# A change to a kernel

A Trainium2 kernel in raw Bass. Each change is traced through the code before it is run; then its result is given, and at the end why.

## The inputs

From the reference program:

~~~python
D_MODEL = 1024
BATCH = 1
SEQ = 512
DEPTH = 2
CHUNK = 64
N_A_LAYERS = DEPTH // 2
N_B_LAYERS = DEPTH - N_A_LAYERS
MLA_HEADS = 8
Q_LORA = 384
KV_LORA = 256
NOPE_DIM = 128
ROPE_DIM = 64
V_DIM = 128
ROPE_THETA = 10000.0
Q_BLOCK = 128
B_HEADS = 16
B_HEAD_DIM = 64
LEFT_CHUNKS = 8
BAND = (LEFT_CHUNKS + 1) * CHUNK
MAX_REL = 256
REL_TABLE = MAX_REL + CHUNK
D_FF = -(-8 * D_MODEL // (3 * 256)) * 256
EPS = 1e-6
DEPTH_2 = 1
N_HEADS = 8
HEAD_DIM = 64
N_KV_GROUPS = 2
HEADS_PER_GROUP = N_HEADS // N_KV_GROUPS
ATTN_WIDTH = N_HEADS * HEAD_DIM
KV_WIDTH = N_KV_GROUPS * HEAD_DIM
CMP_BLOCK = 32
CMP_STRIDE = 16
CMP_HIDDEN = 128
SEL_BLOCK = 64
SEL_TOP = 16
WINDOW = 512
Q_CHUNK = 64
FORCE_BONUS = 1.0e4
NEG_INF = -1.0e30
CONV_CH = 512
CONV_WIDTH = 31
FFN_DIM = 2816
FFN_CONV_WIDTH = 3
NORM_EPS = 1e-6
IN_SIZES = (ATTN_WIDTH, KV_WIDTH, KV_WIDTH, KV_WIDTH, KV_WIDTH, KV_WIDTH, KV_WIDTH,
            3 * N_HEADS, 2 * CONV_CH, 2 * D_MODEL)
N_IN = sum(IN_SIZES)
def setup_inputs(seed=0):
    out = dict(first_inputs(seed))
    for name, value in second_inputs(seed + 1).items():
        if name != "x":
            out[name + "_2"] = value
    return out
def setup_inputs(seed=0):
    import zlib
    import numpy as np
    out = dict(_drawn_inputs(seed))
    spreads = {}
    factors = {'norm1_g_2': 4.783,
     'cmp_pe_k_2': 8.0,
     'cmp_pe_v_2': 7.585,
     'cmp_k_w1_2': 5.377,
     'cmp_k_w2_2': 5.47,
     'conv_dw_b_2': 8.0,
     'conv_ln_g_2': 5.845,
     'conv_ln_b_2': 22.098,
     'norm2_g_2': 2.827,
     'ffn_dw_b_2': 7.447}
    for name, (base, spread) in spreads.items():
        noise = np.random.default_rng([zlib.crc32(name.encode()), seed]).standard_normal(out[name].shape)
        drawn = base * np.exp(spread * noise) if base else spread * noise
        out[name] = __import__('jax').numpy.asarray(drawn.astype(out[name].dtype))
    for name, factor in factors.items():
        out[name] = (out[name] * factor).astype(out[name].dtype)
    return out
~~~

## The kernel

This version passes the check below. Parts that the changes do not touch are left out, as marked.

~~~python
import numpy as np
import concourse.bass as bass
from concourse import mybir
from concourse.alu_op_type import AluOpType as ALU
F32 = mybir.dt.float32
F32R = mybir.dt.float32r
I32 = mybir.dt.int32
ACT = mybir.ActivationFunctionType
AX = mybir.AxisListType
P = 128
T = 512
D = 1024
KD = D // P
FF = 2816
KF = FF // P
QL, KVL = 384, 256
HEADS_A, NOPE, ROPE = 8, 128, 64
PAIRS_B = 8
PAIRS_C = 4
QT = T // P
EPS = 1e-6
# ... lines 22 to 27 left out
HUGE = 3.0e38
# ... lines 29 to 31 left out
    at = 0
# ... lines 33 to 37 left out
def weight_units(w):
    def tile(name, m, ks):
        return [(name, k, [(m * P, (m + 1) * P)]) for k in range(ks)]
    def ffn_units(gate, up, down):
        for j in range(KF):
            yield tile(gate, j, KD)
            yield tile(up, j, KD)
        for half in range(2):
            for kk in range(KF // 2):
# ... lines 47 to 56 stand in the diff
            kn = lambda h: [("mla_ukv", k, [(h * 256, h * 256 + 128)]) for k in range(2)]
            v = lambda h: [("mla_ukv", k, [(h * 256 + 128, h * 256 + 256)]) for k in range(2)]
            qr = [("mla_uq", k, [(h * 192 + 128, h * 192 + 192) for h in (h0, h1)]) for k in range(3)]
            yield q(h0) + q(h1)
            yield qr + kn(h0)
            yield kn(h1) + v(h0) + v(h1)
        for m in range(KD):
            yield tile("mla_o", m, KD)
        yield from ffn_units("gate0", "up0", "down0")
        for p in range(PAIRS_B):
            yield tile("kv", KD + p, KD)
            yield tile("kv", p, KD)
# ... lines 69 to 105 left out
    stream = np.zeros((n, P, KD * P), np.float32)
# ... lines 107 to 109 left out
    return stream
def column_map(items):
    at, where = 0, {}
    for name, n in items:
        where[name] = (at, n)
        at += n
    return where, at
GAINS = [("pre0", 8), ("post0", 8), ("fpre0", 8), ("fpost0", 8), ("gq", 3), ("gkv", 2), ("kvsrc", 8),
         ("pre1", 8), ("post1", 8), ("fpre1", 8), ("fpost1", 8), ("norm1", 8), ("norm2", 8), ("final", 8),
# ... lines 119 to 126 stand in the diff
    def put(name, a):
        at, n = CONST_AT[name]
        c[:, at:at + n] = np.asarray(a, np.float32).reshape(P, n)
    q = np.arange(P)[:, None]
    j = np.arange(T)[None, :]
    put("ident", np.eye(P))
    put("ones", np.ones((P, P)))
    put("eps", np.full(P, EPS))
    put("maskA", np.where((q < CHUNK) & (j >= T - CHUNK), MASKED, 0.0))
    dist = q + (T - P) - j
# ... lines 137 to 147 left out
class Signal:
    def __init__(self, nc, name, unit=1):
        self.sem, self.unit, self.value, self.after, self.known = nc.alloc_semaphore(name), unit, 0, {}, False
    def done(self, *keys):
        self.value += self.unit
        for key in keys:
            self.after[key] = self.value
        return self.sem, self.unit
    def at(self, key):
        return self.sem, self.after[key] if self.known else 1
    def again(self):
        self.value, self.known = 0, True
class Count:
    def wait_ge(self, sem, value):
        return self
    def then_inc(self, sem, value):
        return self
# ... lines 165 to 168 left out
def build(nc, x_in, pos_in, stream, gains_in, consts_in, rel_in, w1_in, out):
    n_units = weight_units(None)[0]
    KB = 1024
    def sb(name, shape, offset, dt=F32):
        return nc.alloc_sbuf_tensor_at(name, shape, dt, offset=offset)
    X = 16512
    HH, HL = X + 16 * KB, X + 32 * KB
    WR = X + 48 * KB
    Y = WR + 24 * KB
# ... lines 178 to 180 left out
    hh = sb("hh", [P, KD, T], HH, F32R)
    hl = sb("hl", [P, KD, T], HL, F32R)
    raw = [sb(f"raw{j}", [P, 1024], WR + 4 * KB * j) for j in range(2)]
# ... lines 184 to 191 left out
    cqh = sb("cqh", [P, 5, T], R2, F32R)
    cql = sb("cql", [P, 5, T], R2 + 10 * KB, F32R)
    krope = sb("krope", [P, T], R2 + 20 * KB)
    cosT = sb("cosT", [P, T], R2 + 22 * KB)
    sinT = sb("sinT", [P, T], R2 + 24 * KB)
    probsA = [sb(f"probsA{j}", [P, 1280], R2 + 26 * KB + 5 * KB * j) for j in range(2)]
    swapA = sb("swapA", [P, T], R2 + 36 * KB)
    maskA = sb("maskA", [P, T], R2 + 38 * KB)
# ... lines 200 to 223 left out
    probsC = [sb("probsC0", [P, 1280], C + 4 * KB), sb("probsC1", [P, 1280], R4)]
    kcz = sb("kcz", [P, 2, 2, 32], C + 14 * KB)
    zpad = [sb(f"zpad{j}", [P, TAPS - 1 + T], (Y, R4)[j]) for j in range(2)]
    zc = sb("zc", [P, 4, T], Y + 4 * KB)
# ... lines 228 to 239 stand in the diff
    vcb = [sb(f"vcb{g}", [64, P], Y + 13 * KB + 512 * g) for g in range(2)]
    hid = [sb(f"hid{j}", [P, 64], C3 + 896 + 256 * j) for j in range(2)]
    rel = sb("rel", [16, 640], Y)
    assert C3 + 896 + 512 <= 229344
    bias_dram = nc.dram_tensor("bias_scratch", (16, P, T), F32, kind="Internal").ap()
    rel_dram = nc.dram_tensor("rel_scratch", (16, 640), F32, kind="Internal").ap()
    bank = [nc.alloc_psum_tensor(f"bank{j}", [P, T], F32) for j in range(8)]
    def cc(name, a=0, n=None):
        o, w = CONST_AT[name]
        return cst[:, o + a:o + a + (w if n is None else n)]
    def gg(name, k=0, n=1):
# ... lines 251 to 258 stand in the diff
    w1_got = [Signal(nc, f"w1_loaded{j}", 16) for j in range(2)]
    out_put = Signal(nc, "out_stored", 16)
    w_hi, w_lo = Signal(nc, "weight_high"), Signal(nc, "weight_low")
    proj, summed = Signal(nc, "projected"), Signal(nc, "summed")
    scored, turned, mixed = Signal(nc, "scored"), Signal(nc, "transposed"), Signal(nc, "mixed")
# ... lines 264 to 273 stand in the diff
    slot, before, last_in = [], [], {}
    for u in range(n_units):
        own = [(n, i) for n in FIRST for i, d in enumerate(((-4, 0), (-3, 1), (3,))) if u - FIRST[n] in d]
        if own:
            j = own[0]
            at = R + KB * OWN_AT[j[0]][j[1]]
            slot.append(slot[last_in[j]] if j in last_in else
                        (sb(f"own_hi{u}", [P, 1024], at, F32R), sb(f"own_lo{u}", [P, 1024], at + 4 * KB, F32R)))
        else:
            j = min((0, 1), key=lambda i: last_in.get(i, -1))
            slot.append((whi[j], wlo[j]))
        before.append(last_in.get(j))
        last_in[j] = u
    def own_slot_free(e, u):
        for n, b in FIRST.items():
            i = {-4: 1, -3: 3, 3: 5}.get(u - b)
            if i is not None and n in ("B", "C"):
                e.wait_ge(*proj.at(("unit", b - 11 + i)))
            elif i is not None and n == "F1":
# ... lines 293 to 301 stand in the diff
        turn["act"] += 1
        if u >= n_units:
            return
        e.wait_ge(*raw_in[u % 2].at(u))
        if before[u] is not None:
            e.wait_ge(*proj.at(("unit", before[u])))
# ... lines 308 to 330 stand in the diff
    ORDER = (0, 2, 1, 3)
    PO = {0: 0, 1: 128, 2: 384, 3: 768}
    GROUPS = ((0, (0, 2)), (1, (1,)), (2, (3,)))
    def W(t):
        return (t + 1) * P
    def pe_scores(e, g, n, pieces):
        b, tiles = GROUPS[g]
        for t in tiles:
            for i, (qf, kf) in enumerate(pieces):
                mm = e.matmul(bank[b][:, SPOT[t][1]:SPOT[t][1] + W(t)], qf[:, t * P:(t + 1) * P], kf[:, 0:W(t)],
                              start=i == 0, stop=i == len(pieces) - 1)
        mm.then_inc(*scored.done((n, g)))
    def dve_min(e, n, t, pb, st, bias, scale):
        b, c = SPOT[t]
        e.tensor_tensor_reduce(out=pb[:, PO[t]:PO[t] + W(t)], in0=bank[b][:, c:c + W(t)], in1=bias[:, T - W(t):T],
                               scale=-scale, scalar=HUGE, op0=ALU.add, op1=ALU.min,
                               accum_out=stat[:, st + t:st + t + 1]).then_inc(*stats.done((n, "min", t)))
    def dve_mins(e, n, pb, st, bias, scale):
        e.wait_ge(*scored.at((n, 0)))
        dve_min(e, n, 0, pb, st, bias, scale)
        dve_min(e, n, 2, pb, st, bias, scale)
        e.wait_ge(*scored.at((n, 1)))
        dve_min(e, n, 1, pb, st, bias, scale)
        e.wait_ge(*scored.at((n, 2)))
        dve_min(e, n, 3, pb, st, bias, scale)
    def act_exp(e, n, pb, st, order=ORDER):
        for t in order:
            r = pb[:, PO[t]:PO[t] + W(t)]
            e.wait_ge(*stats.at((n, "min", t)))
            e.activation(r, r, ACT.Exp, scale=-1.0, bias=stat[:, st + t:st + t + 1],
                         accum_out=stat[:, st + 4 + t:st + 5 + t]).then_inc(*expd.done((n, t)))
    def dve_normalise(e, n, pb, st, gate=None, order=ORDER):
        r = stat[:, st + 8:st + 12]
        e.wait_ge(*expd.at((n, order[-1])))
        e.reciprocal(r, stat[:, st + 4:st + 8]).then_inc(*stats.done((n, "inv")))
        e.wait_ge(*stats.at((n, "inv")))
        if gate is not None:
            e.tensor_tensor(r, r, gate, ALU.mult).then_inc(*stats.done((n, "gated")))
            e.wait_ge(*stats.at((n, "gated")))
        for t in order:
            v = pb[:, PO[t]:PO[t] + W(t)]
            e.tensor_scalar(v, v, stat[:, st + 8 + t:st + 9 + t], None, ALU.mult).then_inc(*normed.done((n, t)))
# ... lines 373 to 386 left out
    def act_spread(e, n, tiles, banks=(5, 6)):
        for t in tiles:
            b = turn_bank("turn_act", banks)
            e.wait_ge(*turned.at((n, t)))
            e.activation(PT[:, 0:t + 1, t * P:(t + 1) * P], bank[b][:, 0:W(t)].rearrange("p (k c) -> p k c", c=P),
                         ACT.Copy).then_inc(*spread.done((n, t)))
# ... lines 393 to 398 left out
    def pe_token_major(e, n, src, banks=(5, 6)):
# ... lines 400 to 407 left out
    def act_token_major(e, n, dst, banks=(5, 6)):
        b = turn_bank("turn_act", banks)
        e.wait_ge(*turned.at(n))
        e.activation(dst[:, :, :], bank[b][:, :].rearrange("p (k c) -> p k c", c=P), ACT.Copy).then_inc(*spread.done(n))
    def dve_scale(e, bk, r, dst, key):
        e.tensor_tensor(dst, bank[bk][:, :], r[:, :], ALU.mult).then_inc(*evicted.done(key))
    def act_square(e, dst, src, key):
        e.activation(dst[:, :], src, ACT.Square).then_inc(*squared.done(key))
    def pe_sum(e, bk, src, first, last, key):
        e.matmul(bank[bk][:, :], ones, src, start=first, stop=last).then_inc(*summed.done(key))
    def dve_mean(e, r, bk, n, key):
        e.wait_ge(*summed.at(key))
        e.tensor_scalar(r[:, :], bank[bk][:, :], 1.0 / n, EPS, ALU.mult, ALU.add).then_inc(*stats.done((key, "mean")))
    def act_root(e, r, key):
        e.wait_ge(*stats.at((key, "mean")))
        e.activation(r[:, :], r[:, :], ACT.Sqrt).then_inc(*made.done((key, "root")))
    def dve_inverse(e, r, key):
        e.wait_ge(*made.at((key, "root")))
        e.reciprocal(r[:, :], r[:, :]).then_inc(*stats.done((key, "inv")))
    def dve_low(e, lo, src, gain, hi, key):
        e.wait_ge(*high.at(key))
        e.scalar_tensor_tensor(lo, src, gain, hi.bitcast(F32), ALU.mult, ALU.subtract).then_inc(*low.done(key))
    TWO_PI = 2 * np.pi
    c1 = float(np.float32(6.28125))
    c2 = float(np.float32(np.round((TWO_PI - c1) * 2 ** 21) / 2 ** 21))
# ... lines 433 to 446 stand in the diff
        elif n in (3, 10):
            op = e.tensor_scalar(kk_[:, :], kk_[:, :], MAGIC, None, ALU.add)
# ... lines 449 to 560 stand in the diff
        for a in range(4):
            b = a ^ 1
            e.activation(swapA[32 * a:32 * a + 32, :], src[32 * b:32 * b + 32, :], ACT.Copy).then_inc(*made.done((key, "swap", a)))
    def rope_dve(e, key, src, dst):
        e.wait_ge(*made.at((key, "swap", 3)))
        e.tensor_tensor(swapA[:, :], swapA[:, :], sinT[:, :], ALU.mult).then_inc(*formed.done((key, "sin")))
        e.tensor_tensor(src[:, :], src[:, :], cosT[:, :], ALU.mult).then_inc(*formed.done((key, "cos")))
        e.wait_ge(*formed.at((key, "cos")))
        e.tensor_tensor(dst[:, :], src[:, :], swapA[:, :], ALU.add).then_inc(*formed.done(key))
    UNIT_A = (("q0", 0, 3, 0), ("q1", 0, 3, 1)), (("qr", 0, 3, 0), ("k0", 3, 2, 1)), (("k1", 3, 2, 0), ("v0", 3, 2, 1), ("v1", 3, 2, 0))
    BEFORE_A = {"q0": "v1", "q1": "v0", "qr": "q0", "k0": "q1", "k1": "qr", "v0": "k0", "v1": "k1"}
    def mla_output_pe(e, u, at, p, which, i):
        name, c0, n, j = UNIT_A[which][i]
# ... lines 574 to 579 stand in the diff
                e.wait_ge(*spread.at((BEFORE_A[name], p - 1)))
        else:
            e.wait_ge(*evicted.at((BEFORE_A[name], p)))
        for k in range(n):
            mm = product(e, u, at + k, bank[5 + j][:, :], cqh[:, c0 + k, :], cql[:, c0 + k, :], k == 0, k == n - 1)
        mm.then_inc(*(proj.done((name, p), ("unit", u)) if i == len(UNIT_A[which]) - 1 else proj.done((name, p))))
        return at + n
    def mla_unit_pe(e, which, p, outputs=(0, 1, 2), u=None, at=0):
        u = next_unit(e) if u is None else u
        for i in outputs:
            if i < len(UNIT_A[which]):
                at = mla_output_pe(e, u, at, p, which, i)
        return u, at
    def mla_values_pe(e, p, i):
        src = (vtmpB, tmp[7])[i]
# ... lines 595 to 605 left out
    def mla_rope_act(e, p):
        e.wait_ge(*evicted.at(("qr", p)))
        e.wait_ge(*formed.at(("rope", p - 1) if p else "rope_k"))
# ... lines 609 to 611 left out
    def mla_evict_dve(e, p, name):
        e.wait_ge(*proj.at((name, p)))
        if name == "q0" and p >= 2:
            e.wait_ge(*scored.at((("A", p - 2), 1, 3)))
# ... lines 616 to 621 left out
    def mla_scores_pe(e, p):
        b = p % 2
        e.wait_ge(*formed.at(("rope", p)))
        for part, rotary in enumerate((((0, 0), (1, 0), (0, 2), (1, 2)), ((0, 1), (1, 1), (0, 3), (1, 3)))):
# ... lines 626 to 636 left out
            for h, t in sorted(rotary, key=lambda ht: (ht[1] == 3, ht)):
                bk, c = SPOT_A[h, t]
                e.matmul(bank[bk][:, c:c + W(t)], qn[b][h][:, t * P:(t + 1) * P], kn[b][h][:, 0:W(t)],
                         start=False, stop=True, skip_group_check=True).then_inc(*scored.done((("A", p), h, t)))
    def mla_mins_dve(e, p):
        if p:
            e.wait_ge(*turned.at((("A", p - 1), 1, 2)))
        else:
            e.wait_ge(*mask_got.at(0))
        for h, t in ((0, 0), (0, 2), (1, 0), (1, 2), (0, 1), (1, 1), (0, 3), (1, 3)):
# ... lines 647 to 650 left out
            e.wait_ge(*scored.at((("A", p), h, t if t else 2)))
            e.tensor_tensor_reduce(out=pb[:, PO[t]:PO[t] + W(t)], in0=bank[bk][:, c:c + W(t)], in1=maskA[:, T - W(t):T],
                                   scale=-SCALE_A, scalar=HUGE, op0=ALU.add, op1=ALU.min,
                                   accum_out=stat[:, st + t:st + t + 1]).then_inc(*stats.done(((("A", p), h), "min", t)))
    def mla_exp_act(e, p):
        for h in range(2):
            if p:
                e.wait_ge(*stats.at(((("A", p - 1), h), "inv")))
        for h, t in ((0, 0), (0, 2), (1, 0), (1, 2), (0, 1), (1, 1), (0, 3), (1, 3)):
            st, r = 16 * h, probsA[h][:, PO[t]:PO[t] + W(t)]
            e.wait_ge(*stats.at(((("A", p), h), "min", t)))
            e.activation(r, r, ACT.Exp, scale=-1.0, bias=stat[:, st + t:st + t + 1],
                         accum_out=stat[:, st + 4 + t:st + 5 + t]).then_inc(*expd.done(((("A", p), h), t)))
    def mla_transposes_pe(e, p, h):
        if h == 0:
            e.wait_ge(*stats.at(((("A", p), 1), "min", 3)))
        for i, parts in enumerate(TURNED):
            if (h, i) == (1, 2):
                e.wait_ge(*spread.at((("A", p), 0, 2)))
            for k, c in parts:
                bk = (2 * h, 2 * h + 1, 4)[i]
                for t in range(k, QT):
                    e.wait_ge(*normed.at(((("A", p), h), t)))
                    mm = e.transpose(bank[bk][:, c + (t - k) * P:c + (t - k + 1) * P],
                                     probsA[h][:, PO[t] + k * P:PO[t] + (k + 1) * P], ident)
            mm.then_inc(*turned.done((("A", p), h, i)))
    def mla_spread_act(e, p, h):
        for i, (at, w) in enumerate(((0, 512), (512, 512), (1024, 256))):
            e.wait_ge(*turned.at((("A", p), h, i)))
            e.activation(PTB[h][:, at:at + w], bank[(2 * h, 2 * h + 1, 4)[i]][:, 0:w], ACT.Copy)\
                .then_inc(*spread.done((("A", p), h, i)))
    MIXED_IN = (7, 1)
    def mla_times_v_pe(e, p, h):
# ... lines 684 to 690 stand in the diff
        mm.then_inc(*mixed.done(("A", p, h)))
    def mla_out_act(e, p, h):
        e.wait_ge(*mixed.at(("A", p, h)))
        e.activation(oh[:, 2 * p + h, :], bank[MIXED_IN[h]][:, :], ACT.Copy).then_inc(*high.done(("A", p, h)))
    def mla_out_dve(e, p, h):
        e.wait_ge(*high.at(("A", p, h)))
# ... lines 697 to 704 stand in the diff
            more = p + 1 < NA
            mla_scores_pe(e, p)
            if more:
                mla_unit_pe(e, 0, p + 1)
                mla_unit_pe(e, 1, p + 1)
            mla_transposes_pe(e, p, 0)
            if more:
                u, at = mla_unit_pe(e, 2, p + 1, (0,))
            mla_transposes_pe(e, p, 1)
            if more:
                mla_unit_pe(e, 2, p + 1, (1, 2), u, at)
            mla_times_v_pe(e, p, 0)
            if more:
                mla_values_pe(e, p + 1, 0)
# ... lines 719 to 730 stand in the diff
        shifted = bass.AP(tensor=rel_dram.tensor, offset=P - 1, ap=[[640, 16], [-1, P], [1, T]])
        e.dma_start(bias_dram, shifted).then_inc(*bias_put.done(0))
        for p in range(NA):
            more = p + 1 < NA
# ... lines 735 to 739 left out
            if more:
                mla_rope_act(e, p + 1)
                round_unit(e)
            mla_spread_act(e, p, 0)
            mla_spread_act(e, p, 1)
            if more:
                round_unit(e)
            mla_out_act(e, p, 0)
            if more:
# ... lines 749 to 763 stand in the diff
            mla_evict_dve(e, 0, name)
        for p in range(NA):
            more = p + 1 < NA
# ... lines 767 to 783 left out
        for _ in range(n):
            e.matmul(bank[bk][:, 0:P], ones, ident, start=True, stop=True)
    def token_sums_pe(e, bk, src, first, last):
        for t in range(QT):
            mm = e.matmul(bank[bk][:, t:t + 1], src[:, t * P:(t + 1) * P], ones[:, 0:1], start=first and t == 0,
                          stop=last and t == QT - 1, skip_group_check=True)
        return mm
    def spread_tokens_pe(e, bk, key, col):
        e.wait_ge(*stats.at((key, "tokens")))
        for t in range(QT):
            mm = e.matmul(bank[bk][:, t * P:(t + 1) * P], stat[:, col + t:col + t + 1].to_broadcast([P, P]), ident,
                          start=True, stop=True)
        mm.then_inc(*summed.done((key, "inverse")))
    def add_square(e, key, m, through):
        e.wait_ge(*squared.at((key, m)))
        if m > 1:
            e.wait_ge(*formed.at((key, "sq", m - 1)))
        e.tensor_tensor(tmp[7][:, :], tmp[7][:, :], through[m % len(through)][:, :], ALU.add).then_inc(*formed.done((key, "sq", m)))
    def square_tile(e, key, m, src, through):
        if m > len(through):
            e.wait_ge(*formed.at((key, "sq", m - len(through))))
        act_square(e, through[m % len(through)] if m else tmp[7], src, (key, m))
    def token_root_pe(e, key, spare, sums):
        fill_clock(e, 2, spare)
        e.wait_ge(*formed.at((key, "sq", KD - 2)))
# ... lines 809 to 887 left out
    def join_act(e, key, gain, through, second=None, both=True):
# ... lines 889 to 895 left out
    def join_root_act(e, key, both=True):
# ... lines 897 to 910 left out
    def join_dve(e, key, before, post, gain, through, second=None):
# ... lines 912 to 963 left out
    def ffn_act(e, key, conv):
        for j in range(KF):
            if j >= (1 if conv else 3):
                round_unit(e)
            if conv:
                for r, part in enumerate(("gate", "up")):
# ... lines 970 to 974 left out
                    e.activation(bank[4 + r][:, :], tmp[2 + r][:, :], ACT.Identity, scale=gg("fdw", (r * KF + j) * 3 + 2),
                                 bias=gg("fdwb", r * KF + j)).then_inc(*made.done((key, part, j)))
# ... lines 977 to 1026 left out
            e.tensor_tensor(u[:, :], (bank[5] if conv else u)[:, :], g[:, :], ALU.mult).then_inc(*formed.done((key, "product", j)))
            e.wait_ge(*formed.at((key, "product", j)))
            e.tensor_scalar(fh[:, j, :], u[:, :], 1.0, None, ALU.mult).then_inc(*formed.done((key, "high", j)))
# ... lines 1030 to 1058 left out
    def pair_mins_dve(e, n, h, pb, bias, scale, order=ORDER):
        st = 16 * h
        for t in order:
            bk, c = PAIR_SPOT[h, t]
            e.wait_ge(*scored.at((n, h, bk)))
            e.tensor_tensor_reduce(out=pb[:, PO[t]:PO[t] + W(t)], in0=bank[bk][:, c:c + W(t)], in1=bias[:, T - W(t):T],
                                   scale=-scale, scalar=HUGE, op0=ALU.add, op1=ALU.min,
# ... lines 1066 to 1350 left out
            e.tensor_scalar(bank[6][:, :], zp[:, 0:T], gg("dw", c * TAPS), gg("dwb", c), ALU.mult, ALU.add)\
                .then_inc(*formed.done(("tap", c, 0)))
            e.tensor_scalar(bank[7][:, :], zp[:, 1:1 + T], gg("dw", c * TAPS + 1), None, ALU.mult)\
# ... lines 1354 to 1386 left out
            e.tensor_tensor(zc[:, c, :], zc[:, c, :], rs[2][:, :], ALU.mult).then_inc(*formed.done(("unit", c)))
# ... lines 1388 to 1533 left out
            e.tensor_scalar(biasC[h][:, :], cc("dist"), -8.0 * SLOPES[2 * p + h], None, ALU.mult).then_inc(*formed.done(("biasC", p, h)))
# ... lines 1535 to 1586 left out
    def merge_pe(e):
# ... lines 1588 to 1614 left out
        token_sums_pe(e, 6, tmp[7], True, True).then_inc(*summed.done(("x2", KD - 1)))
        project_and_root_pe(e, 3, hh, hl, ("F2", "up", 0), "x2")
    def merge_act(e):
        for m in range(KD):
            round_unit(e)
            e.wait_ge(*formed.at(("merge", m)))
            e.activation(mh[:, m, :], tmp[2 + m % 2][:, :], ACT.Copy).then_inc(*high.done(("merge", m)))
        root_table_act(e, "x2")
        for m in range(KD):
            round_unit(e)
            e.wait_ge(*joined.at(("x2", m)))
            e.activation(hh[:, m, :], x[:, m, :], ACT.Copy, scale=gg("norm2", m)).then_inc(*high.done(("x2", m)))
            square_tile(e, "x2", m, x[:, m, :], bank[4:6])
        join_root_act(e, "x2", False)
    def merge_dve(e):
        for m in range(KD):
            ba, bb, ta, tb = 2 * (m % 2), 2 * (m % 2) + 1, 2 + m % 2, 4 + m % 2
            e.wait_ge(*proj.at(("attn_br", m)))
            if m in (0, 4):
                e.wait_ge(*made.at(("gate", 11 + m)))
            e.tensor_tensor(tmp[ta][:, :], bank[ba][:, :], gsig[:, m, :], ALU.mult).then_inc(*evicted.done(("attn_br", m)))
            e.tensor_tensor(tmp[tb][:, :], bank[bb][:, :], gsig[:, 8 + m, :], ALU.mult).then_inc(*evicted.done(("conv_br", m)))
            e.wait_ge(*evicted.at(("conv_br", m)))
            e.tensor_tensor(tmp[ta][:, :], tmp[ta][:, :], tmp[tb][:, :], ALU.add).then_inc(*formed.done(("merge", m)))
            e.wait_ge(*high.at(("merge", m)))
            e.tensor_tensor(ml[:, m, :], tmp[ta][:, :], mh[:, m, :].bitcast(F32), ALU.subtract).then_inc(*low.done(("merge", m)))
        for m in range(KD):
            e.wait_ge(*proj.at(("x", m)))
            e.tensor_tensor(x[:, m, :], bank[m % 2][:, :], x[:, m, :], ALU.add).then_inc(*joined.done(("x2", m)))
# ... lines 1644 to 1649 left out
    def final_dve(e):
        e.wait_ge(*summed.at((("F2", "down"), "inverse")))
        for k in range(KD):
            e.scalar_tensor_tensor(y[:, k, :], x[:, k, :], gg("final", k), bank[7][:, :], ALU.mult, ALU.mult)\
                .then_inc(*joined.done(("out", k)))
    def final_act(e):
        for k in range(KD):
            e.wait_ge(*joined.at(("out", k)))
            e.dma_start(out_v[:, k, :], y[:, k, :]).then_inc(*out_put.done(k))
# ... lines 1659 to 1668 stand in the diff
    def tensor_program(e):
        latents_pe(e)
        mla_pe(e)
        out_pe(e, "oA")
# ... lines 1673 to 1713 left out
        turn.update(pe=0, act=0, turn_pe=0, turn_act=0)
# ... lines 1715 to 1723 left out
    with block:
        @block.sync
        def _(e):
            sync_program(e)
        @block.gpsimd
        def _(e):
            gpsimd_program(e)
        @block.tensor
        def _(e):
            tensor_program(e)
        @block.scalar
        def _(e):
            scalar_program(e)
        @block.vector
        def _(e):
            vector_program(e)
def kernel(**inputs):
# ... lines 1741 to 1753 left out
    stream = weight_units(weights)
# ... lines 1755 to 1780 left out
~~~

## The check

Each version is built for the chip and then run in the instruction-level simulator with its race detector on. The run must end, and the outputs must be finite and agree with the reference within bounds. A version can fail by a data race, a semaphore race, a deadlock, NaN or inf, wrong values, a read of memory that it has not written, or a refusal by the build. The simulator fills memory that was never written with NaN and refuses most reads of bytes that still belong to an earlier tile.

## Change 1, to the kernel above

~~~diff
--- before.py
+++ after.py
@@ -47,10 +47,10 @@
                 yield [(down, 2 * kk + r, [((4 * half + m) * P, (4 * half + m + 1) * P)])
                        for r in range(2) for m in range(4)]
     def plan():
+        kr = (QL + KVL, QL + KVL + ROPE)
+        yield [("mla_a", k, [kr, kr]) for k in range(KD)]
         for m in range(5):
             yield tile("mla_a", m, KD)
-        kr = (QL + KVL, QL + KVL + ROPE)
-        yield [("mla_a", k, [kr, kr]) for k in range(KD)]
         for p in range(HEADS_A // 2):
             h0, h1 = 2 * p, 2 * p + 1
             q = lambda h: [("mla_uq", k, [(h * 192, h * 192 + 128)]) for k in range(3)]
@@ -119,8 +119,8 @@
          ("dw", 4 * TAPS), ("dwb", 4), ("lng", 4), ("lnb", 4), ("fdw", 2 * KF * 3), ("fdwb", 2 * KF),
          ("pek", 16), ("pev", 16), ("w2k", P), ("w2v", 64)]
 GAIN_AT, N_GAIN = column_map(GAINS)
-CONSTS = [("ident", P), ("ones", P), ("cdist", 4 * 32), ("cmask", 4 * 32), ("cvalid", 4 * 32), ("inv", 1),
-          ("sgn", 1), ("eps", 1), ("dist", T), ("maskA", T)]
+CONSTS = [("inv", 1), ("sgn", 1), ("eps", 1), ("pad", 1), ("ones", P), ("ident", P), ("cdist", 4 * 32),
+          ("cmask", 4 * 32), ("cvalid", 4 * 32), ("dist", T), ("maskA", T)]
 CONST_AT, N_CONST = column_map(CONSTS)
 def shape_constants():
     c = np.zeros((P, N_CONST), np.float32)
@@ -228,12 +228,13 @@
     tmp = [sb(f"tmp{j}", [P, T], C + 2 * KB * j) for j in range(8)]
     rs = [sb(f"rs{j}", [P, T], C + 16 * KB + 2 * KB * ((j + 2) % 3)) for j in range(3)]
     C2 = C + 22 * KB
-    n_fixed = CONST_AT["maskA"][0]
+    n_fixed, n_early = CONST_AT["maskA"][0], CONST_AT["cdist"][0]
+    g_early = GAIN_AT["dw"][0]
     cst = sb("cst", [P, n_fixed], C2)
     gn = sb("gn", [P, N_GAIN], C2 + ((n_fixed * 4 + 31) // 32) * 32)
     C3 = C2 + ((n_fixed * 4 + 31) // 32) * 32 + ((N_GAIN * 4 + 31) // 32) * 32
     pos_i = sb("positions", [P, T], Y + 8 * KB, I32)
-    rope_tmp = [sb(f"rope_tmp{j}", [P, T], Y + 10 * KB + 2 * KB * j) for j in range(3)]
+    rope_tmp = [sb(f"rope_tmp{j}", [P, T], Y + (10, 12, 14, 4)[j] * KB) for j in range(4)]
     stat = sb("stat", [P, 64], C3)
     gtok = sb("gtok", [P, QT, 24], C3 + 256)
     pC = sb("pC", [P, QT, 64], Y + 12 * KB)
@@ -251,8 +252,9 @@
         return gn[:, GAIN_AT[name][0] + k:GAIN_AT[name][0] + k + n]
     ident, ones = cc("ident"), cc("ones")
     raw_in = [Signal(nc, f"raw_loaded{j}", 16) for j in range(2)]
-    x_got = [Signal(nc, f"x_loaded{j}", 16) for j in range(2)]
+    x_got = [Signal(nc, f"x_loaded{j}", 16) for j in range(5)]
     gains_got, consts_got = Signal(nc, "gains_loaded", 16), Signal(nc, "consts_loaded", 16)
+    later_gains_got, later_consts_got = Signal(nc, "later_gains_loaded", 16), Signal(nc, "later_consts_loaded", 16)
     pos_got, mask_got = Signal(nc, "positions_loaded", 16), Signal(nc, "mask_loaded", 16)
     rel_got, rel_put, bias_put = Signal(nc, "rel_loaded", 16), Signal(nc, "rel_stored", 16), Signal(nc, "bias_stored", 16)
     bias_got = [Signal(nc, f"bias_loaded{j}", 16) for j in range(2)]
@@ -264,10 +266,12 @@
     high, squared, expd = Signal(nc, "high_part"), Signal(nc, "squared"), Signal(nc, "exponent")
     spread, made = Signal(nc, "transposed_copied"), Signal(nc, "function_applied")
     evicted, low, stats = Signal(nc, "evicted"), Signal(nc, "low_part"), Signal(nc, "statistic")
+    first_low = Signal(nc, "first_weight_low")
     normed, joined, formed = Signal(nc, "normalised"), Signal(nc, "joined"), Signal(nc, "vector_formed")
     every = raw_in + x_got + bias_got + w1_got + [
-        gains_got, consts_got, pos_got, mask_got, rel_got, rel_put, bias_put, out_put, w_hi, w_lo, proj, summed, scored,
+        gains_got, consts_got, later_gains_got, later_consts_got, first_low, pos_got, mask_got, rel_got, rel_put, bias_put, out_put, w_hi, w_lo, proj, summed, scored,
         turned, mixed, high, squared, expd, spread, made, evicted, low, stats, normed, joined, formed]
+    X_PIECES = (0, 1, 2, 4, 6)
     turn = {}
     FIRST = {"F0": 26, "B": 92, "F1": 124, "C": 190}
     OWN_AT = {"F0": (72, 80, 64), "B": (0, 8, 16), "F1": (48, 56, 36), "C": (0, 8, 16)}
@@ -293,9 +297,16 @@
                 e.wait_ge(*proj.at(("qB", PAIRS_B - 1)))
             elif i == 5:
                 e.wait_ge(*high.at(("A", NA - 1, 1)))
+    def low_done(e, u):
+        e.wait_ge(*(first_low if u < 2 else w_lo).at(u))
     def load_units(e):
         for u in range(2, n_units):
-            e.wait_ge(*w_lo.at(u - 2))
+            low_done(e, u - 2)
+            if u == 4:
+                e.dma_start(maskA[:, :], consts_in[:, n_fixed:n_fixed + T]).then_inc(*mask_got.done(0))
+                e.dma_start(rel[:, 255:575], rel_in).then_inc(*rel_got.done(0))
+                e.dma_start(cst[:, n_early:n_fixed], consts_in[:, n_early:n_fixed]).then_inc(*later_consts_got.done(0))
+                e.dma_start(gn[:, g_early:], gains_in[:, g_early:]).then_inc(*later_gains_got.done(0))
             e.dma_start(raw[u % 2][:, :], stream[u, :, :]).then_inc(*raw_in[u % 2].done(u))
     def round_unit(e):
         u = turn["act"]
@@ -308,23 +319,29 @@
         own_slot_free(e, u)
         e.activation(slot[u][0][:, :], raw[u % 2][:, :], ACT.Copy).then_inc(*w_hi.done(u))
     def low_units(e):
-        for u in range(n_units):
+        for u in range(2, n_units):
             e.wait_ge(*w_hi.at(u))
             e.tensor_tensor(slot[u][1][:, :], raw[u % 2][:, :], slot[u][0][:, :].bitcast(F32), ALU.subtract)\
                 .then_inc(*w_lo.done(u))
+    def first_low_dve(e, u):
+        e.wait_ge(*w_hi.at(u))
+        e.tensor_tensor(slot[u][1][:, :], raw[u % 2][:, :], slot[u][0][:, :].bitcast(F32), ALU.subtract)\
+            .then_inc(*first_low.done(u))
     def next_unit(e):
         u = turn["pe"]
         turn["pe"] += 1
-        e.wait_ge(*w_lo.at(u))
+        low_done(e, u)
         return u
     def product(e, u, blk, o, h, l, first, last):
         wh, wl = (w[:, blk * P:(blk + 1) * P] for w in slot[u])
         e.matmul(o, wh, h, start=first, stop=False)
         e.matmul(o, wh, l, start=False, stop=False)
         return e.matmul(o, wl, h, start=False, stop=last)
-    def project(e, bk, hb, lb, key, ks=KD):
+    def project(e, bk, hb, lb, key, ks=KD, between={}):
         u = next_unit(e)
         for k in range(ks):
+            if k in between:
+                between[k]()
             mm = product(e, u, k, bank[bk][:, :], hb[:, k, :], lb[:, k, :], k == 0, k == ks - 1)
         mm.then_inc(*proj.done(key, ("unit", u)))
     SPOT = {0: (0, 0), 2: (0, 128), 1: (1, 0), 3: (2, 0)}
@@ -433,14 +450,15 @@
     c3 = float(np.float32(TWO_PI - c1 - c2))
     MAGIC = 1.5 * 2.0 ** 23
     PI32 = 3.1415925
-    ang, kk_, rr = rope_tmp
+    ang, kk_, rr, rr_cos = rope_tmp
     def dve_table(e, n):
-        if n:
-            e.wait_ge(*(made.at("sin") if n == 9 else made.at("cos") if n == 16 else formed.at(("table", n - 1))))
         if n == 0:
             e.wait_ge(*pos_got.at(0))
             op = e.tensor_copy(ang[:, :], pos_i[:, :])
-        elif n == 1:
+        else:
+            e.wait_ge(*formed.at(("table", n - 1)))
+            r = rr if n < 9 else rr_cos
+        if n == 1:
             op = e.tensor_scalar(ang[:, :], ang[:, :], cc("inv"), None, ALU.mult)
         elif n in (2, 9):
             op = e.tensor_scalar(kk_[:, :], ang[:, :], float(1.0 / TWO_PI), 0.0 if n == 2 else 0.25, ALU.mult, ALU.add)
@@ -449,112 +467,171 @@
         elif n in (4, 11):
             op = e.tensor_scalar(kk_[:, :], kk_[:, :], -MAGIC, None, ALU.add)
         elif n in (5, 12):
-            op = e.scalar_tensor_tensor(rr[:, :], kk_[:, :], -c1, ang[:, :], ALU.mult, ALU.add)
+            op = e.scalar_tensor_tensor(r[:, :], kk_[:, :], -c1, ang[:, :], ALU.mult, ALU.add)
         elif n in (6, 13):
-            op = e.scalar_tensor_tensor(rr[:, :], kk_[:, :], -c2, rr[:, :], ALU.mult, ALU.add)
+            op = e.scalar_tensor_tensor(r[:, :], kk_[:, :], -c2, r[:, :], ALU.mult, ALU.add)
         elif n in (7, 14):
-            op = e.scalar_tensor_tensor(rr[:, :], kk_[:, :], -c3, rr[:, :], ALU.mult, ALU.add)
+            op = e.scalar_tensor_tensor(r[:, :], kk_[:, :], -c3, r[:, :], ALU.mult, ALU.add)
         elif n == 8:
-            op = e.tensor_scalar(rr[:, :], rr[:, :], PI32, -PI32, ALU.min, ALU.max)
+            op = e.tensor_scalar(r[:, :], r[:, :], PI32, -PI32, ALU.min, ALU.max)
         elif n == 15:
-            e.tensor_scalar(rr[:, :], rr[:, :], float(np.pi / 2), None, ALU.add).then_inc(*formed.done("quarter"))
+            e.tensor_scalar(r[:, :], r[:, :], float(np.pi / 2), None, ALU.add).then_inc(*formed.done("quarter"))
             e.wait_ge(*formed.at("quarter"))
-            op = e.tensor_scalar(rr[:, :], rr[:, :], PI32, -PI32, ALU.min, ALU.max)
-        elif n == 16:
-            op = e.tensor_scalar(sinT[:, :], sinT[:, :], cc("sgn"), None, ALU.mult)
+            op = e.tensor_scalar(r[:, :], r[:, :], PI32, -PI32, ALU.min, ALU.max)
         op.then_inc(*formed.done(("table", n)))
+    LAT = {0: "q", 1: "q", 2: "q", 3: "kv", 4: "kv"}
+    R_AT = {"x": 48, "q": 36, "kv": 40}
+    R_BANK = {"x": 4, "q": 0, "kv": 1}
+    SQ_INTO = {0: tmp[1], 1: bank[6], 2: bank[7], 3: tmp[2], 4: tmp[5]}
+    def latent_sums_pe(e, name, parts):
+        for i, (wait, src) in enumerate(parts):
+            e.wait_ge(*wait)
+            mm = token_sums_pe(e, R_BANK[name], src, i == 0, i == len(parts) - 1)
+        mm.then_inc(*summed.done((name, "tokens")))
     def latents_pe(e):
+        e.wait_ge(*formed.at("warm"))
+        for _ in range(16):
+            e.matmul(bank[4][:, 0:P], tmp[3][:, 0:P], tmp[3][:, 0:P], start=True, stop=True)
         u = next_unit(e)
-        for k in range(KD):
-            e.wait_ge(*low.at(("pre0", k)))
-            mm = product(e, u, k, bank[0][:, :], hh[:, k, :], hl[:, k, :], k == 0, k == KD - 1)
-            if k == KD - 1:
-                mm.then_inc(*proj.done(("a", 0), ("unit", u)))
-            e.wait_ge(*squared.at(("x", k)))
-            pe_sum(e, 7, tmp[k % 2][:, :], k == 0, k == KD - 1, ("x", k))
-        for m in range(1, 5):
-            if m >= 3:
-                e.wait_ge(*evicted.at(("a", m - 3)))
-            project(e, m % 3, hh, hl, ("a", m))
-            e.wait_ge(*squared.at(("a", m - 1)))
-            if m == 4:
-                e.wait_ge(*stats.at((("x", 7), "mean")))
-            pe_sum(e, 6 if m < 4 else 7, tmp[(m - 1) % 2][:, :], m in (1, 4), m == 3, ("a", m - 1))
-        e.wait_ge(*evicted.at(("a", 3)))
-        project(e, 0, hh, hl, "kr")
-        e.wait_ge(*squared.at(("a", 4)))
-        pe_sum(e, 7, tmp[0][:, :], False, True, ("a", 4))
+        for k in range(KD + 1):
+            if k < KD:
+                e.wait_ge(*high.at(("pre0", k)))
+                e.matmul(bank[5][:, :], slot[u][0][:, k * P:(k + 1) * P], hh[:, k, :], start=k == 0, stop=False)
+                e.matmul(bank[5][:, :], slot[u][1][:, k * P:(k + 1) * P], hh[:, k, :], start=False, stop=False)
+            if k:
+                e.wait_ge(*low.at(("pre0", k - 1)))
+                mm = e.matmul(bank[5][:, :], slot[u][0][:, (k - 1) * P:k * P], hl[:, k - 1, :], start=False, stop=k == KD)
+        mm.then_inc(*proj.done("kr", ("unit", u)))
+        project(e, 0, hh, hl, ("a", 0))
+        project(e, 1, hh, hl, ("a", 1), between={
+            2: lambda: latent_sums_pe(e, "x", ((formed.at(("x", "sq", KD - 2)), tmp[7]), (squared.at(("x", KD - 1)), tmp[0]))),
+            6: lambda: spread_tokens_pe(e, 4, "x", 48)})
+        project(e, 2, hh, hl, ("a", 2))
+        project(e, 3, hh, hl, ("a", 3))
+        e.wait_ge(*made.at(("x", "inv")))
+        project(e, 4, hh, hl, ("a", 4), between={
+            1: lambda: latent_sums_pe(e, "q", ((formed.at(("lat", "sq", 2)), tmp[1]),)),
+            6: lambda: spread_tokens_pe(e, 0, "q", 36)})
+    def latent_root_act(e, name):
+        if name == "x":
+            e.wait_ge(*stats.at(("x", "mean")))
+            e.activation(stat[:, 48:52], stat[:, 32:36], ACT.Sqrt).then_inc(*made.done(("x", "root")))
+        else:
+            c = R_AT[name]
+            e.wait_ge(*stats.at((name, "mean")))
+            e.activation(stat[:, c:c + 4], stat[:, c:c + 4], ACT.Sqrt).then_inc(*made.done((name, "root")))
+    def latent_inverse_act(e, name):
+        e.wait_ge(*summed.at((name, "inverse")))
+        e.activation(rs[("x", "q", "kv").index(name)][:, :], bank[R_BANK[name]][:, :], ACT.Copy).then_inc(*made.done((name, "inv")))
+    def latent_act(e, m):
+        g = gg("gq", m) if m < 3 else gg("gkv", m - 3)
+        e.wait_ge(*proj.at(("a", m)))
+        e.activation(cqh[:, m, :], bank[m][:, :], ACT.Copy, scale=g).then_inc(*high.done(("a", m)))
+        if m == 1:
+            e.wait_ge(*formed.at(("x", "sq", 6)))
+        act_square(e, SQ_INTO[m], bank[m][:, :], ("a", m))
     def latents_act(e):
-        e.dma_start(gn[:, :], gains_in).then_inc(*gains_got.done(0))
-        e.dma_start(cst[:, :], consts_in[:, 0:n_fixed]).then_inc(*consts_got.done(0))
+        e.dma_start(gn[:, 0:g_early], gains_in[:, 0:g_early]).then_inc(*gains_got.done(0))
+        e.dma_start(cst[:, 0:n_early], consts_in[:, 0:n_early]).then_inc(*consts_got.done(0))
         e.dma_start(pos_i[:, :], pos_in.to_broadcast([P, T])).then_inc(*pos_got.done(0))
-        e.dma_start(maskA[:, :], consts_in[:, n_fixed:n_fixed + T]).then_inc(*mask_got.done(0))
-        e.dma_start(rel[:, 255:575], rel_in).then_inc(*rel_got.done(0))
         round_unit(e)
         e.wait_ge(*gains_got.at(0))
         e.wait_ge(*consts_got.at(0))
         for k in range(KD):
             if k == 4:
                 round_unit(e)
-            if k % 4 == 0:
-                e.wait_ge(*x_got[k // 4].at(0))
+            if k in X_PIECES:
+                e.wait_ge(*x_got[X_PIECES.index(k)].at(0))
             e.activation(hh[:, k, :], x[:, k, :], ACT.Copy, scale=gg("pre0", k)).then_inc(*high.done(("pre0", k)))
-            if k >= 2:
-                e.wait_ge(*summed.at(("x", k - 2)))
-            act_square(e, tmp[k % 2], x[:, k, :], ("x", k))
-            if k == 4:
-                e.wait_ge(*formed.at(("table", 8)))
-                e.activation(sinT[:, :], rr[:, :], ACT.Sin).then_inc(*made.done("sin"))
-        act_root(e, rs[0], ("x", 7))
+        for k in range(KD):
+            if k == 2:
+                round_unit(e)
+            if k == KD - 1:
+                act_square(e, tmp[0], x[:, k, :], ("x", k))
+            else:
+                square_tile(e, "x", k, x[:, k, :], bank[6:8])
         round_unit(e)
-        for m in range(5):
-            if m:
-                round_unit(e)
-            if m == 3:
-                act_root(e, rs[1], ("a", 2))
-            e.wait_ge(*evicted.at(("a", m)))
-            g = gg("gq", m) if m < 3 else gg("gkv", m - 3)
-            e.activation(cqh[:, m, :], tmp[2 + m % 4][:, :], ACT.Copy, scale=g).then_inc(*high.done(("a", m)))
-            if m >= 2:
-                e.wait_ge(*summed.at(("a", m - 2)))
-            else:
-                e.wait_ge(*summed.at(("x", 6 + m)))
-            act_square(e, tmp[m % 2], tmp[2 + m % 4][:, :], ("a", m))
-            if m == 0:
-                e.wait_ge(*formed.at(("table", 15)))
-                e.activation(cosT[:, :], rr[:, :], ACT.Sin).then_inc(*made.done("cos"))
+        latent_act(e, 0)
+        latent_root_act(e, "x")
+        latent_inverse_act(e, "x")
+        round_unit(e)
+        latent_act(e, 1)
+        e.wait_ge(*formed.at(("table", 8)))
+        e.activation(sinT[:, :], rr[:, :], ACT.Sin).then_inc(*made.done("sin"))
+        e.wait_ge(*formed.at(("table", 15)))
+        e.activation(cosT[:, :], rr_cos[:, :], ACT.Sin).then_inc(*made.done("cos"))
+        round_unit(e)
+        latent_act(e, 2)
+        e.wait_ge(*evicted.at("kr"))
+        rope_act(e, "rope_k", tmp[6])
+        round_unit(e)
+        latent_root_act(e, "q")
+        latent_act(e, 3)
+        latent_inverse_act(e, "q")
         e.wait_ge(*formed.at("rel_ends"))
         e.dma_start(rel_dram, rel[:, :]).then_inc(*rel_put.done(0))
-        round_unit(e)
+    def latent_low_dve(e, m):
+        e.wait_ge(*squared.at(("a", m)))
+        e.scalar_tensor_tensor(cql[:, m, :], bank[m][:, :], gg("gq", m) if m < 3 else gg("gkv", m - 3),
+                               cqh[:, m, :].bitcast(F32), ALU.mult, ALU.subtract).then_inc(*low.done(("a", m)))
+    def latent_square_dve(e, m):
+        e.wait_ge(*squared.at(("a", m)))
+        if m == 2:
+            e.wait_ge(*formed.at(("lat", "sq", 1)))
+        e.tensor_tensor(tmp[1][:, :], tmp[1][:, :], SQ_INTO[m][:, :], ALU.add).then_inc(*formed.done(("lat", "sq", m)))
+    def latent_mean_dve(e, name, n):
+        c = R_AT[name]
+        e.wait_ge(*summed.at((name, "tokens")))
+        e.scalar_tensor_tensor(stat[:, c:c + 4], bank[R_BANK[name]][:, 0:QT], 1.0 / n, stat[:, 44:48], ALU.mult, ALU.add)\
+            .then_inc(*stats.done((name, "mean")))
+    def latent_inverse_dve(e, name):
+        c = R_AT[name]
+        e.wait_ge(*made.at((name, "root")))
+        e.reciprocal(stat[:, c:c + 4], stat[:, c:c + 4]).then_inc(*stats.done((name, "tokens")))
     def latents_dve(e):
+        e.memset(tmp[3][:, 0:P], 0.0).then_inc(*formed.done("warm"))
+        first_low_dve(e, 0)
         e.wait_ge(*gains_got.at(0))
         e.wait_ge(*consts_got.at(0))
-        tables = iter(range(17))
         for k in range(KD):
+            if k == 4:
+                first_low_dve(e, 1)
             dve_low(e, hl[:, k, :], x[:, k, :], gg("pre0", k), hh[:, k, :], ("pre0", k))
-            if k < 7:
+        tables = iter(range(16))
+        for k in range(1, KD - 1):
+            add_square(e, "x", k, bank[6:8])
+            dve_table(e, next(tables))
+            if k > 3:
                 dve_table(e, next(tables))
-                dve_table(e, next(tables))
-        dve_mean(e, rs[0], 7, D, ("x", 7))
-        dve_table(e, next(tables))
-        dve_inverse(e, rs[0], ("x", 7))
-        e.wait_ge(*stats.at((("x", 7), "inv")))
-        for m in range(5):
-            if m == 3:
-                dve_mean(e, rs[1], 6, QL, ("a", 2))
-                dve_inverse(e, rs[1], ("a", 2))
-            e.wait_ge(*proj.at(("a", m)))
-            if m == 4:
-                e.wait_ge(*squared.at(("a", 0)))
-            dve_scale(e, m % 3, rs[0], tmp[2 + m % 4][:, :], ("a", m))
-            dve_low(e, cql[:, m, :], tmp[2 + m % 4][:, :], gg("gq", m) if m < 3 else gg("gkv", m - 3), cqh[:, m, :], ("a", m))
-            if m < 2:
-                dve_table(e, next(tables))
+        latent_low_dve(e, 0)
+        e.wait_ge(*summed.at(("x", "tokens")))
+        e.tensor_scalar(stat[:, 32:36], bank[4][:, 0:QT], 1.0 / D, EPS, ALU.mult, ALU.add).then_inc(*stats.done(("x", "mean")))
+        e.wait_ge(*stats.at(("x", "mean")))
+        e.tensor_scalar(stat[:, 44:48], stat[:, 32:36], EPS, None, ALU.mult).then_inc(*stats.done("eps"))
+        latent_inverse_dve(e, "x")
+        for _ in range(4):
+            dve_table(e, next(tables))
+        e.wait_ge(*made.at(("x", "inv")))
+        dve_scale(e, 5, rs[0], tmp[6][:, :], "kr")
+        latent_low_dve(e, 1)
+        latent_square_dve(e, 1)
+        for n in tables:
+            dve_table(e, n)
         e.wait_ge(*rel_got.at(0))
         e.tensor_scalar(rel[:, 255:575], rel[:, 255:575], float(CHUNK) ** 0.5, None, ALU.mult).then_inc(*formed.done("rel"))
         e.wait_ge(*formed.at("rel"))
         e.tensor_copy(rel[:, 0:255], rel[:, 255:256].to_broadcast([16, 255])).then_inc(*formed.done("rel_far"))
         e.tensor_copy(rel[:, 575:640], rel[:, 574:575].to_broadcast([16, 65])).then_inc(*formed.done("rel_ends"))
+        latent_low_dve(e, 2)
+        latent_square_dve(e, 2)
+        e.wait_ge(*made.at("sin"))
+        e.tensor_scalar(sinT[:, :], sinT[:, :], cc("sgn"), None, ALU.mult).then_inc(*formed.done("signed"))
+        e.wait_ge(*made.at("cos"))
+        e.wait_ge(*formed.at("signed"))
+        latent_mean_dve(e, "q", QL)
+        rope_dve(e, "rope_k", tmp[6], krope)
+        latent_inverse_dve(e, "q")
+        latent_low_dve(e, 3)
     SCALE_A = float(NOPE + ROPE) ** -0.5
     NA = HEADS_A // 2
     def rope_act(e, key, src):
@@ -574,6 +651,9 @@
         if name == "q1" and p:
             e.wait_ge(*stats.at(((("A", p - 1), 1), "min", 1)))
         if (name, p) == ("q0", 0):
+            e.wait_ge(*evicted.at("kr"))
+            e.wait_ge(*low.at(("a", 2)))
+        if (name, p) == ("k0", 0):
             e.wait_ge(*low.at(("a", 4)))
         if BEFORE_A[name] in ("v0", "v1"):
             if p:
@@ -684,7 +764,6 @@
         e.wait_ge(*spread.at((("A", p), h, 2)))
         if p == 0:
             e.wait_ge(*spread.at(("v1", 0)))
-            e.wait_ge(*stats.at((("a", 4), "mean")))
         for k in range(QT):
             mm = e.matmul(bank[MIXED_IN[h]][:, k * P:T], vA[p % 2][h][:, k, :], PTB[h][:, PT_AT[k]:PT_AT[k] + T - k * P],
                           start=k == 0, stop=k == QT - 1)
@@ -697,8 +776,14 @@
         e.tensor_tensor(ol[:, 2 * p + h, :], bank[MIXED_IN[h]][:, :], oh[:, 2 * p + h, :].bitcast(F32), ALU.subtract)\
             .then_inc(*low.done(("A", p, h)))
     def mla_pe(e):
-        for which in range(3):
-            mla_unit_pe(e, which, 0)
+        e.wait_ge(*later_gains_got.at(0))
+        mla_unit_pe(e, 0, 0)
+        e.wait_ge(*made.at(("q", "inv")))
+        latent_sums_pe(e, "kv", ((squared.at(("a", 3)), tmp[2]), (squared.at(("a", 4)), tmp[5])))
+        u, at = mla_unit_pe(e, 1, 0, (0,))
+        spread_tokens_pe(e, 1, "kv", 40)
+        mla_unit_pe(e, 1, 0, (1,), u, at)
+        mla_unit_pe(e, 2, 0)
         mla_values_pe(e, 0, 0)
         mla_values_pe(e, 0, 1)
         for p in range(NA):
@@ -719,12 +804,15 @@
                 mla_values_pe(e, p + 1, 1)
             mla_times_v_pe(e, p, 1)
     def mla_act(e):
-        e.wait_ge(*evicted.at("kr"))
-        rope_act(e, "rope_k", tmp[6])
         round_unit(e)
-        act_root(e, rs[2], ("a", 4))
+        latent_act(e, 4)
+        latent_root_act(e, "kv")
         round_unit(e)
+        latent_inverse_act(e, "kv")
+        e.activation(stat[:, 28:29], cc("eps"), ACT.Exp).then_inc(*made.done("exp_table"))
         mla_rope_act(e, 0)
+        round_unit(e)
+        e.wait_ge(*later_gains_got.at(0))
         round_unit(e)
         mla_values_act(e, 0)
         e.wait_ge(*rel_put.at(0))
@@ -749,15 +837,16 @@
                 mla_values_act(e, p + 1)
         mla_out_act(e, NA - 1, 1)
     def mla_dve(e):
-        e.wait_ge(*proj.at("kr"))
-        dve_scale(e, 0, rs[0], tmp[6][:, :], "kr")
-        rope_dve(e, "rope_k", tmp[6], krope)
+        e.wait_ge(*made.at(("q", "inv")))
         mla_evict_dve(e, 0, "q0")
+        latent_low_dve(e, 4)
+        latent_mean_dve(e, "kv", KVL)
         mla_evict_dve(e, 0, "q1")
-        dve_mean(e, rs[2], 7, KVL, ("a", 4))
-        dve_inverse(e, rs[2], ("a", 4))
-        e.wait_ge(*stats.at((("a", 4), "inv")))
+        latent_inverse_dve(e, "kv")
+        e.wait_ge(*later_gains_got.at(0))
+        e.wait_ge(*later_consts_got.at(0))
         mla_evict_dve(e, 0, "qr")
+        e.wait_ge(*made.at(("kv", "inv")))
         mla_evict_dve(e, 0, "k0")
         rope_dve(e, ("rope", 0), tmp[6], qr[0])
         for name in ("k1", "v0", "v1"):
@@ -1659,10 +1748,12 @@
         e.wait_ge(*out_put.at(KD - 1))
     def sync_program(e):
         x_v = x_in.rearrange("(k p) t -> p k t", p=P)
-        e.dma_start(x[:, 0:4, :], x_v[:, 0:4, :]).then_inc(*x_got[0].done(0))
         e.dma_start(raw[0][:, :], stream[0, :, :]).then_inc(*raw_in[0].done(0))
-        e.dma_start(x[:, 4:8, :], x_v[:, 4:8, :]).then_inc(*x_got[1].done(0))
-        e.dma_start(raw[1][:, :], stream[1, :, :]).then_inc(*raw_in[1].done(1))
+        for i, k in enumerate(X_PIECES):
+            if i == 3:
+                e.dma_start(raw[1][:, :], stream[1, :, :]).then_inc(*raw_in[1].done(1))
+            last = (X_PIECES + (KD,))[i + 1]
+            e.dma_start(x[:, k:last, :], x_v[:, k:last, :]).then_inc(*x_got[i].done(0))
         load_units(e)
     def gpsimd_program(e):
         low_units(e)
~~~

### Trace

1. The hunks in diff order.
 - `plan`: the rotary-key unit moves from stream index 5 to 0; tiles a0..a4 become units 1..5.
 - `CONSTS`: reordered, plus a `pad` column; cst and gn are each loaded in two parts.
 - `rope_tmp`: a fourth tile, at Y+4K.
 - Signals: five `x_got`, `later_*`, `first_low`.
 - `load_units`: four DMAs at u=4. Low parts of units 0 and 1 go to Vector, the others stay on GpSimd. `project` gains `between`.
 - `dve_table`: cosine uses `rr_cos`; table 16 is dropped.
 - Latents: rewritten for PE, ACT and DVE, over banks 0-7, tmp 0-3 and 5-7, stat 32-52.
 - MLA prologue: waits and order change; the bank 7 wait goes. SP loads x in pieces.

2. Layout. Early constants are 4+128+128 = 260 columns. n_fixed goes from 1155 to 1156, so bytes go from 4620 to 4624, and both round to 4640; gn and C3 do not move. `rel` covers Y..Y+2560, `rr_cos` Y+4K..6K, `pos_i` Y+8K..10K, the other three Y+10K..16K. These are disjoint. `put` goes by name, so reordering is harmless, and `c` starts as zeros.

3. Unit accounting on ACT. Rounds: 0 at the start, 1 at k=4, 2 in the square loop, 3 after it, 4 after the x inverse, 5 after cos, 6 after `rope_act`. Then `mla_act` does 7, 8, 9, 10. Before: 0..7, then 8, 9, 10. Both give eleven. Slots alternate, so `before[2]=0`, `before[3]=1`, and so on. Key ("unit",0) is set by the kr product and ("unit",1..5) by `project`.

4. Raw buffers. Load 2 waits first_low 0, load 3 waits first_low 1, load 4 waits w_lo 2. Each low part waits w_hi, so ACT has also finished with raw. `low_units` starts at 2 and `first_low_dve` covers 0 and 1: all units are covered once, one engine per semaphore. Is a split counter read with the wrong key? `low_done` selects by u<2, and both printed users go through it.

5. x squares. m=0 goes to tmp[7], m=1,3,5 to bank 7, m=2,4,6 to bank 6, m=7 to tmp[0]. m=3 waits sq 1 and m=6 waits sq 4, so ACT never writes a bank Vector still reads. PE sums tmp[7] after sq 6 and tmp[0] after squared 7. In bank 4 the first token matmul starts, clearing the bits; the later columns overwrite, and the second source accumulates. The warm-up matmuls in bank 4 precede on the same engine and read tmp[3] after "warm".

6. Tables. The Vector loop k=1..6 issues one table each and a second for k=4,5,6: nine, n=0..8. Then four (9..12), then 13..15. For n=0 no later branch matches and op stays the copy. n=9 overwrites `kk_` after waiting formed table 8. Old n=9 waited for sin because `rr` was reused; n≥12 now writes `rr_cos`. Sin reads `rr` after 8, cos reads `rr_cos` after 15. The sign multiply follows `made.at("sin")`, and `rope_dve` follows "signed" and "cos". That closes the removed waits.

7. Does the arithmetic survive dropping the x factor? Formerly a = raw·r, with inverse 1/sqrt(r²·mean(raw²)+eps). The product raw·r/sqrt(r²M+eps) equals raw/sqrt(M+eps/r²), and eps/r² = eps·(mean x²+eps). stat[32:36] holds mean+EPS and stat[44:48] that times EPS, so it matches. kr is still scaled by rs[0]. Latent inverses land in rs[1] and rs[2], the tiles the former `act_root` calls filled; the eviction lines are left out.

8. Same-engine read of stat[44:48] in the q mean: is its write awaited? Vector waited made ("x","inv"), which ACT sets after summed ("x","inverse"), which PE sets after stats ("x","tokens"), a later stats value than "eps". Closed.

9. Is bank 5 read before kr is projected? `dve_scale(e, 5, ...)` has no proj wait. It waits made ("x","inv"); ACT passed round 2 before that, whose wait is proj ("unit",0), the kr product. Ordered.

10. Bank reuse.
 - Bank 6 takes a1's square after sq 6 of x, and bank 7 takes a2's; Vector reads each after squared.
 - `latent_low_dve` waits squared(a,m), which follows ACT's other read of that bank, so the two engines do not meet there.
 - Bank 4 is rewritten for a4 after made ("x","inv").
 - Banks 0 and 1 take token sums after PE saw formed lat sq 2. The lows of a0 and a1 come earlier on Vector, whose queue the Trainium skill gives as strict FIFO with a pipe flush between operations.
 - Spreads wait on stats "tokens", issued after the mean read.
 - q0 into bank 5 waits evicted kr. q1 into bank 6 follows PE's own wait on lat sq 2.
 - Bank 7 for `mla_times_v_pe` was last read by lat sq 2, so the deleted stats wait has lost its object.
 - Bank 3 and bank 4 readers end at low a4, awaited before k0. Bank 0 is released by made q inv. Bank 1's ACT reader ends at made kv inv, which Vector awaits before evicting k0, ahead of `formed ("rope",0)` that scores wait for.

11. Deadlock walk, first half. ACT round 2 needs proj unit 0: highs and lows exist by then, with w_hi 1 issued at k=4 for Vector's `first_low_dve(e, 1)`. Round 3 needs a0, which needs first_low 1. Root x needs PE's sums inside a1, needing w_lo 2 and sq 6, both available. Inverse x needs the spread at k=6, needing Vector's reciprocal. Cos needs tables 13..15, which follow kr and squared a1, both earlier in ACT. rel_got comes from SP after w_lo 2. Closed.

12. Second half. Root q needs sums in a4: w_lo 5 from round 5, sq 2 from latent_act 2. ACT does a3 before waiting for spread q; Vector's reciprocal follows `rope_dve`, whose swaps are already issued. Round 7 needs unit 5. Root kv needs the kv mean: PE needs made q inv, squared a3 and a4; `latent_act(e, 4)` precedes the root. Before its mean Vector needs q0, which needs unit 6 and `later_gains_got`. PE issues qr before the kv spread, and Vector forms the kv inverse before waiting for qr. k0 waits low a4 and evicted q1; Vector's wait on made kv inv is met because ACT's inverse precedes `mla_rope_act`. Round 10 needs unit 8, rounded already. No cycle.

13. Late constants and gains: Vector waits both before qr; ACT and PE wait the gains. g_early starts at `dw`, beyond gq, gkv and the printed norm gains. ident, ones, inv, sgn and eps are early. The Exp priming reads `cc("eps")` and writes stat[28:29], outside 16+8..16+12 = 24..28.

14. Operands. Squares from PSUM to PSUM are fp32, allowed for ACT. Each Vector instruction has one PSUM tensor. `latent_mean_dve` reads four PSUM columns and one SBUF tile. GpSimd touches no PSUM. x pieces 0:1, 1:2, 2:4, 4:6, 6:8 cover all eight, with matching waits. tmp[2] and tmp[5] for the kv sums are not written by a printed neighbour in between.

15. Weighing. No fault is established. The left-out lines are the MLA evictions and any other tile in Y near Y+4K, but every printed path holds. The riskiest access is Vector's read of bank 5 for kr, closed by ACT's wait on proj of unit 0 before made ("x","inv"); next is the reuse of banks 0 and 1 for token sums, closed by `formed.at(("lat", "sq", 2))`. The forecast is that the version meets the check.

Verdict before the run: it passes the check (chance of passing: 82 in 100).

### Result

The version passed the check. It also gave the right result on a Trainium2 chip.

## Why change 1 passed

A near version failed with a data race:

~~~text
PsumBankConflict: PSUM bank conflict (core 0): Activation READ(bank4) and the earlier DVE READ(bank4) both use PSUM bank 4, partitions 0-31, and nothing orders them: the earlier instruction is DVE instruction #28 and engine Activation is only synchronized with DVE instructions through #24.
[cut]
~~~

From that version to this one:

~~~diff
--- before.py
+++ after.py
@@ -481,5 +481,5 @@
         op.then_inc(*formed.done(("table", n)))
     LAT = {0: "q", 1: "q", 2: "q", 3: "kv", 4: "kv"}
-    R_AT = {"x": 32, "q": 36, "kv": 40}
+    R_AT = {"x": 48, "q": 36, "kv": 40}
     R_BANK = {"x": 4, "q": 0, "kv": 1}
     SQ_INTO = {0: tmp[1], 1: bank[6], 2: bank[7], 3: tmp[2], 4: tmp[5]}
@@ -506,5 +506,5 @@
         project(e, 1, hh, hl, ("a", 1), between={
             2: lambda: latent_sums_pe(e, "x", ((formed.at(("x", "sq", KD - 2)), tmp[7]), (squared.at(("x", KD - 1)), tmp[0]))),
-            6: lambda: spread_tokens_pe(e, 4, "x", 32)})
+            6: lambda: spread_tokens_pe(e, 4, "x", 48)})
         project(e, 2, hh, hl, ("a", 2))
         project(e, 3, hh, hl, ("a", 3))
@@ -515,6 +515,6 @@
     def latent_root_act(e, name):
         if name == "x":
-            e.wait_ge(*summed.at(("x", "tokens")))
-            e.activation(stat[:, 32:36], bank[4][:, 0:QT], ACT.Sqrt, scale=1.0 / D, bias=cc("eps")).then_inc(*made.done(("x", "root")))
+            e.wait_ge(*stats.at(("x", "mean")))
+            e.activation(stat[:, 48:52], stat[:, 32:36], ACT.Sqrt).then_inc(*made.done(("x", "root")))
         else:
             c = R_AT[name]
@@ -606,5 +606,7 @@
         latent_low_dve(e, 0)
         e.wait_ge(*summed.at(("x", "tokens")))
-        e.tensor_scalar(stat[:, 44:48], bank[4][:, 0:QT], EPS / D, EPS * EPS, ALU.mult, ALU.add).then_inc(*stats.done("eps"))
+        e.tensor_scalar(stat[:, 32:36], bank[4][:, 0:QT], 1.0 / D, EPS, ALU.mult, ALU.add).then_inc(*stats.done(("x", "mean")))
+        e.wait_ge(*stats.at(("x", "mean")))
+        e.tensor_scalar(stat[:, 44:48], stat[:, 32:36], EPS, None, ALU.mult).then_inc(*stats.done("eps"))
         latent_inverse_dve(e, "x")
         for _ in range(4):
~~~

The easiest place to break was the read of the x token sums in bank 4. In the near version `latent_root_act` waited only `summed.at(("x", "tokens"))` and took its Sqrt from `bank[4][:, 0:QT]`. Vector waited on the same signal and formed `stat[:, 44:48]` from the same bank. Both waits order the readers behind PE and neither orders them against each other.

The message names that pair of reads on bank 4. Counting the printed Vector instructions from 1, the memset is #1, `add_square` for k=6 is #24 and the `stat[:, 44:48]` operation is #28. PE waited on that #24 before its x token sums, so ACT knew Vector only through #24. The match is counted from the code.

Now Vector alone reads the token sums, into `stat[:, 32:36]`. ACT waits `stats.at(("x", "mean"))` and roots the SBUF copy, and the eps term also comes from that copy. ACT's later Copy of bank 4, for the spread inverse, follows PE's wait on `("x", "tokens")`, which Vector signals after its bank read.

The rule is that two engines may not use one bank and quadrant unordered, reads included. It stands in the message and in the Trainium skill's PSUM page, which measured ScalarE-read with VectorE-read colliding on trn2. The passing version ran correctly on a chip; no chip run of the near one is shown.

The trace in hindsight. Step 10 decided the outcome by walking bank reuse. For bank 4, though, it covered only the rewrite for a4, the spread's wait on "tokens" and the end of the a4 readers. It never asked whether ACT and Vector both read the token sums there. Step 7 noted what `stat[:, 32:36]` holds, without tying it to ACT's root or to the bank. Step 15 ranked bank 5 as riskiest, so the real danger was closed only in part. The recounts hold: 260 early columns, 4640 bytes, eleven rounds, nine tables and then four. The pass settles, for these runs, the doubts about left-out MLA evictions and other tiles in Y, on which step 15 leaned; step 7 also left the use of `rs[1]` and `rs[2]` to left-out lines.

To carry over. When a statistic moves into a PSUM bank and both ScalarE and VectorE need it, list every reader of that bank and find a wait between the two engines; a shared wait on PE's sum does not order them.
